# A change to a kernel

A Trainium2 kernel in raw Bass. Each change is traced through the code before it is run; then its result is given, and at the end why.

## The inputs

From the reference program:

~~~python
D_MODEL = 1024
BATCH = 1
SEQ = 1024
DEPTH = 2
DEC_BATCH = 8
DEC_SEQ = 16
PAST_LEN = 1024
CHUNK = 64
N_A = DEPTH // 2
N_B = DEPTH - N_A
HGRN_EXPAND = 128
A_WIDTH = D_MODEL
A_HEADS = A_WIDTH // HGRN_EXPAND
A_DK = HGRN_EXPAND
A_DV = A_WIDTH // A_HEADS
B_HEADS = 16
Q_LORA = 512
KV_LORA = 256
NOPE_DIM = 128
ROPE_DIM = 64
B_DV = 128
B_WIDTH = B_HEADS * B_DV
Q_BLOCK = 128
ROPE_BASE = 10000.0
EPS = 1e-6
NEG_INF = -1e30
ATTN_SCALE = (NOPE_DIM + ROPE_DIM) ** -0.5
ALPHA = (2 * DEPTH) ** 0.25
BETA = (8 * DEPTH) ** -0.25
kernel_name = 'hybrid_hgrn2_mla_yoco_stream_step'
_drawn_inputs = setup_inputs
def setup_inputs(seed: int = 0) -> dict:
    key = jax.random.key(seed)
    ks = jax.random.split(key, 20)
    nrm = lambda k, shp, s: jax.random.normal(k, shp, jnp.float32) * s
    return {
        'x_prompt': nrm(ks[0], (BATCH, SEQ, D_MODEL), 1.0),
        'x_sample': nrm(ks[1], (DEC_BATCH, DEC_SEQ, D_MODEL), 1.0),
        'state_hgrn': nrm(ks[2], (N_A, DEC_BATCH, A_HEADS, A_DK, A_DV), 0.5),
        'cache_ckv': nrm(ks[3], (DEC_BATCH, PAST_LEN, KV_LORA), 1.0),
        'cache_krope': nrm(ks[4], (DEC_BATCH, PAST_LEN, ROPE_DIM), 1.0),
        'w_in_a': nrm(ks[5], (N_A, D_MODEL, 4 * A_WIDTH), D_MODEL ** -0.5),
        'lb_gamma': nrm(ks[6], (N_A + 1, A_WIDTH), 0.1),
        'a_norm_g': 1.0 + nrm(ks[7], (N_A, A_DV), 0.02),
        'w_out_a': nrm(ks[8], (N_A, A_WIDTH, D_MODEL), BETA * A_WIDTH ** -0.5),
        'w_dkv': nrm(ks[9], (D_MODEL, KV_LORA + ROPE_DIM), D_MODEL ** -0.5),
        'kv_norm_g': 1.0 + nrm(ks[10], (KV_LORA,), 0.02),
        'w_uk': nrm(ks[11], (KV_LORA, B_HEADS, NOPE_DIM), KV_LORA ** -0.5),
        'w_uv': nrm(ks[12], (KV_LORA, B_HEADS, B_DV), KV_LORA ** -0.5),
        'w_in_b': nrm(ks[13], (N_B, D_MODEL, Q_LORA + B_WIDTH), D_MODEL ** -0.5),
        'q_norm_g': 1.0 + nrm(ks[14], (N_B, Q_LORA), 0.02),
        'w_uq': nrm(ks[15], (N_B, Q_LORA, B_HEADS * (NOPE_DIM + ROPE_DIM)), Q_LORA ** -0.5),
        'w_out_b': nrm(ks[16], (N_B, B_WIDTH, D_MODEL), BETA * B_WIDTH ** -0.5),
        'ln_g': 1.0 + nrm(ks[17], (DEPTH, D_MODEL), 0.02),
        'ln_b': nrm(ks[18], (DEPTH, D_MODEL), 0.02),
    }
def setup_inputs(seed=0):
    import zlib
    import numpy as np
    out = dict(_drawn_inputs(seed))
    spreads = {}
    factors = {'cache_ckv': 5.324,
     'cache_krope': 8.0,
     'a_norm_g': 8.0,
     'kv_norm_g': 2.73,
     'w_uk': 3.165,
     'q_norm_g': 8.0,
     'w_uq': 2.881}
    for name, (base, spread) in spreads.items():
        noise = np.random.default_rng([zlib.crc32(name.encode()), seed]).standard_normal(out[name].shape)
        drawn = base * np.exp(spread * noise) if base else spread * noise
        out[name] = jnp.asarray(drawn.astype(out[name].dtype))
    for name, factor in factors.items():
        out[name] = (out[name] * factor).astype(out[name].dtype)
    return out
~~~

## The kernel

This version passes the check below. Parts that the changes do not touch are left out, as marked.

~~~python
from contextlib import ExitStack
import numpy as np
import concourse.bass as bass
from concourse import mybir
F32 = mybir.dt.float32
F32R = mybir.dt.float32r
I32 = mybir.dt.int32
ACT = mybir.ActivationFunctionType
ALU = mybir.AluOpType
AX = mybir.AxisListType
P = 128
D = 1024
KD = D // P
SEQ, NSEQ, SLEN, PAST = 1024, 8, 16, 1024
T = SEQ + NSEQ * SLEN
# ... lines 16 to 22 left out
HEADS, QL, KVL, RD, NOPE, DV = 16, 512, 256, 64, 128, 128
QD = NOPE + RD
# ... lines 25 to 90 left out
def phase_mixer_a(nc, k, x_all):
# ... lines 92 to 94 left out
    with ExitStack() as ctx:
# ... lines 96 to 124 left out
        on = m.sb("a_on", [4, P])
# ... lines 126 to 166 left out
        block = ctx.enter_context(nc.Block())
# ... lines 168 to 172 left out
        def heads(eng, body):
            body(0, True, False)
            body(1, True, True)
            with eng.Fori(2, AH - 1) as h:
# ... lines 177 to 179 left out
        def step_out(eng, s, h):
            if s in ("S0", "S1"):
                eng.wait_ge(state_step, h * NPB + (4 * int(s[1]) + 4 - NPB))
            else:
                eng.wait_ge(out_of[s], h)
# ... lines 185 to 194 left out
        def _(sp):
# ... lines 196 to 200 left out
            def body(h, proj, gla):
# ... lines 202 to 206 left out
                if proj:
# ... lines 208 to 236 left out
            heads(sp, body)
# ... lines 238 to 240 left out
        def _(pe):
# ... lines 242 to 321 left out
            def body(h, proj, gla):
                if not proj:
# ... lines 324 to 350 left out
            heads(pe, body)
        @block.scalar
        def _(act):
# ... lines 354 to 373 left out
            def body(h, proj, gla):
                if proj and not (isinstance(h, int) and h == 0):
# ... lines 376 to 384 left out
                if proj:
# ... lines 386 to 394 left out
                if proj:
# ... lines 396 to 412 left out
                if proj:
# ... lines 414 to 420 left out
                    for i, (dst, src, sc) in enumerate(((kdec, nz, 1.0), (kin, bm, -1.0), (qin, bm, 1.0), (qex, bb, 1.0))):
# ... lines 422 to 424 left out
            heads(act, body)
        @block.gpsimd
        def _(pool):
# ... lines 428 to 432 left out
            def body(h, proj, gla):
# ... lines 434 to 451 left out
                if proj:
# ... lines 453 to 463 left out
            heads(pool, body)
        @block.vector
        def _(dve):
# ... lines 467 to 489 left out
            def body(h, proj, gla):
# ... lines 491 to 543 left out
                if proj and not (isinstance(h, int) and h == 0):
# ... lines 545 to 554 left out
                if proj:
# ... lines 556 to 572 left out
                if proj:
# ... lines 574 to 595 left out
                if proj:
# ... lines 597 to 615 left out
            heads(dve, body)
def token_tiles(eng, body):
    body(0, 0, False, False)
    body(1, 1, True, False)
    with eng.Fori(1, NT // 2) as pair:
# ... lines 621 to 625 left out
class Arena:
    def __init__(self, nc, *regions):
        self.nc, self.regions = nc, [list(r) for r in regions]
    def take(self, name, shape, dt=F32):
        n = 4
        for s in shape:
            n *= s
        return self.nc.alloc_sbuf_tensor_at(name, [P] + list(shape), dt, offset=self.reserve(n))
    def reserve(self, n):
        n = (n + 31) // 32 * 32
        region = next(r for r in self.regions if r[0] + n <= r[1])
        region[0] += n
        return region[0] - n
# ... lines 639 to 650 left out
KEPT = 2 * 4 * T + 2 * 2 * SEQ + 2 * SEQ
NCOL = (QL + HEADS * DV) // P
NCQ = QL // P
KV = KVL + RD
def middle_programs(nc, k, m, kept_at, heads):
# ... lines 656 to 665 left out
    first = Arena(nc, (kept_at, kept_at + size))
    w_h = first.take("m_w_h", [nk, D], F32R)
    w_l = first.take("m_w_l", [nk, D], F32R)
    w_raw = Arena(nc, (kept_at + size // 2, kept_at + size)).take("m_w_raw", [nk, D])
    cq_at = kept_at + 4 * 4 * T
    kept = Arena(nc, (kept_at, kept_at + 4 * KEPT))
    k.cq_h = kept.take("cq_h", [4, T], F32R)
    cq_raw = Arena(nc, (cq_at, cq_at + 4 * 4 * T)).take("m_cq_raw", [4, T])
# ... lines 674 to 676 left out
    col_at, kvw_at, stage_at = heads.weights_at - 4 * KD * P * 4, heads.weights_at, heads.stage_at
    few = Arena(nc, (kept_at + size, col_at))
# ... lines 679 to 692 left out
    col = Arena(nc, (col_at, kvw_at))
    c_h = col.take("m_c_h", [2, KD, P], F32R)
    c_l = col.take("m_c_l", [2, KD, P], F32R)
    c_raw = Arena(nc, (kvw_at - 2 * KD * P * 4, kvw_at)).take("m_c_raw", [2, KD, P])
    key = Arena(nc, (kvw_at, stage_at))
    kvw_h = key.take("m_kvw_h", [KD, KV], F32R)
    kvw_l = key.take("m_kvw_l", [KD, KV], F32R)
    kvw_raw = Arena(nc, (stage_at - KD * KV * 4, stage_at)).take("m_kvw_raw", [KD, KV])
    acts_at = nc.sbuf_top
    early = Arena(nc, (stage_at, acts_at))
    g_h = early.take("m_g_h", [2, nk, P], F32R)
    g_l = early.take("m_g_l", [2, nk, P], F32R)
    g_raw = Arena(nc, (stage_at + 2 * nk * P * 4, acts_at)).take("m_g_raw", [2, nk, P])
# ... lines 706 to 708 left out
    late = Arena(nc, (stage_at + STAGE * 4, acts_at), (kept_at + 4 * KEPT, kept_at + size))
    sg = late.take("m_sg", [2, T])
    sums = late.take("m_sums", [T])
    rs_row = late.take("m_rs_row", [T])
    rt = late.take("m_rt", [2, 2, half])
    sq = late.take("m_sq", [KVL])
    cn = late.take("m_cn", [2, KVL])
    krn = late.take("m_krn", [2, 2, RD])
    kvg = late.take("m_kvg", [KVL])
# ... lines 718 to 732 left out
    gate_stored = [m.sem(f"m_gate_stored{i}") for i in range(2)]
# ... lines 734 to 736 left out
     ch_ready, cl_ready, c_done, cq_out, sums_step, sig_done, gate_out, kv_loaded, kvh_ready, kvl_ready,
     ss_done, ms9_ready, rs9_ready, rep_ready, spread, spread_out, cq_scaled, cq_high, cq_low,
     kv_done, kms_done, krs_step, c_ready, rope_step, kr_ready, turned_k, th_k, tl_k) = (
        m.sem(f"m_{s}") for s in ("first_high first_low wh_ready wl_ready gh_ready gl_ready y_done sum_done stats_done mv_done "
                                  "rstd_step norm_done x_ready turned th_done tl_done const_set gain_done "
                                  "ch_ready cl_ready c_done cq_out sums_step sig_done gate_out kv_loaded kvh_ready kvl_ready "
                                  "ss_done ms9_ready rs9_ready rep_ready spread spread_out cq_scaled cq_high cq_low "
                                  "kv_done kms_done krs_step c_ready rope_step kr_ready turned_k th_k tl_k").split())
    block = Programs()
    def columns_free(eng, i):
        if i < NCQ:
# ... lines 748 to 753 stand in the diff
    @block.sync
    def _(sp):
        def load_columns(i):
            if i >= 2:
                sp.wait_ge(c_done, i - 1)
            sp.dma_start(c_raw[:, i % 2], w_cols[:, :, i * P:(i + 1) * P]).then_inc(c_loaded[i % 2], 16)
        for i in range(nk):
            if i % GP == 0:
                sp.dma_start(g_raw[:, 0, i:i + GP], og_tiles[:, i:i + GP, 0:P]).then_inc(first_loaded[i // GP], 16)
            sp.dma_start(w_raw[:, i], w_rows[i]).then_inc(w_loaded[i], 16)
        sp.dma_start(g_raw[:, 1], og_tiles[:, :, P:2 * P]).then_inc(g_loaded[1], 16)
# ... lines 765 to 772 left out
        def store_gate(j):
            sp.wait_ge(gate_out, j + 1)
            sp.dma_start(d["scratch_gate"][j], sg[:, j % 2]).then_inc(gate_stored[j % 2], 16)
# ... lines 776 to 778 left out
            sp.wait_ge(c_ready, t + 1)
            sp.dma_start(ckv, cn[:, t % 2]).then_inc(kv_stored[t % 2], 16)
            sp.wait_ge(kr_ready, t + 1)
            sp.dma_start(kr, krn[:, t % 2, 0]).then_inc(kv_stored[t % 2], 16)
        for i in range(NCOL):
            if i + 2 < NCOL:
                load_columns(i + 2)
            j = i - 1 - NCQ
            if j >= 0:
                store_gate(j)
                if behind_gate(j)[1] is not None:
# ... lines 790 to 799 stand in the diff
    def _(pool):
        nc.gpsimd.memset(mhalf[:], -0.5).then_inc(const_set, 1)
        nc.gpsimd.memset(eps[:], EPS).then_inc(const_set, 1)
        nc.gpsimd.memset(ones[:], 1.0).then_inc(const_set, 1)
        pool.wait_ge(const_set, 3)
        pool.dma_start(gain[:], ln_g.partition_broadcast(P)).then_inc(ln_loaded, 16)
        pool.dma_start(shift[:], ln_b.partition_broadcast(P)).then_inc(ln_loaded, 16)
        pool.dma_start(cos[:].rearrange("p a b -> p (a b)"), d["cos_nat"]).then_inc(const_loaded, 16)
        pool.dma_start(sin[:].rearrange("p a b -> p (a b)"), d["sin_nat"]).then_inc(const_loaded, 16)
        with nc.allow_non_contiguous_dma(reason="2 KB of gains, once"):
            pool.dma_start(qg[:], d["q_norm_g"][0].rearrange("(a p) -> p a", p=P)).then_inc(const_loaded, 16)
# ... lines 811 to 841 left out
    def _(pe):
# ... lines 843 to 888 left out
        def spread_rows(tiles, b):
            for n, t in enumerate(tiles):
# ... lines 891 to 913 left out
        for j in range(HEADS):
# ... lines 915 to 934 left out
    def _(act):
# ... lines 936 to 982 left out
        def column_tile(i):
# ... lines 984 to 990 left out
            else:
# ... lines 992 to 994 left out
                else:
                    act.wait_ge(gate_stored[j % 2], 16 * (j // 2))
# ... lines 997 to 1009 left out
        for j in range(HEADS):
# ... lines 1011 to 1027 left out
            if 12 <= j < 15:
                heads.split_high(act, 2 * (j - 12))
                heads.split_high(act, 2 * (j - 12) + 1)
    @block.vector
    def _(dve):
# ... lines 1033 to 1133 left out
        for j in range(HEADS):
            column_tile(NCQ + j)
            if j == 0:
                dve.wait_ge(ss_done, 1)
                nc.vector.tensor_scalar(ms9[:], bank[:, 6, 0:NT], 1.0 / QL, EPS, ALU.mult, ALU.add).then_inc(ms9_ready, 1)
# ... lines 1139 to 1149 left out
            if 12 <= j < 15:
                heads.split_low(dve, 2 * (j - 12))
                heads.split_low(dve, 2 * (j - 12) + 1)
    def bank_free(pe, b):
        if b < 3:
            pe.wait_ge(gate_out, HEADS - 1)
        elif b < 6:
            pe.wait_ge(gate_out, HEADS)
# ... lines 1158 to 1162 left out
    block.w_loaded, block.x_loaded, block.stored = w_loaded, x_loaded, stored
    block.S = dict(wh_ready=wh_ready, wl_ready=wl_ready, first_high=first_high, first_low=first_low, gh_ready=gh_ready, gl_ready=gl_ready,
                   y_done=y_done, sum_done=sum_done, stats_done=stats_done, mv_done=mv_done, rstd_step=rstd_step, norm_done=norm_done,
                   x_ready=x_ready, gain_done=gain_done)
    return block
PAIRS = HEADS // 2
QB = SEQ // P
GQ = 2 * P
ORDER = [(0, 0), (0, 2), (0, 1), (0, 3), (1, 0), (1, 2), (1, 1), (1, 3)]
NG = len(ORDER)
STAGE = 4 * 2 * QD + 4 * GQ
UNITS = 2 * NG
# ... lines 1175 to 1178 left out
    e, g = ORDER[G]
    return e, 2 * g + half, g
TSTEPS = [(u, i, min(4, 2 * place_of(u)[2] + 2 - i)) for u in range(UNITS)
          for i in range(1 - unit(u)[1], 2 * place_of(u)[2] + 2, 4)]
PROJ = ["QA0", "QA1", "KA0", "KA1", "QA2", "R0", "R1", "R2", "V0", "V1", "UT", "V2", "V3",
        "KB0", "QB0", "KB1", "QB1", "QB2", "QL"]
NP = len(PROJ)
PLACE = {"R1": 0, "R2": 2, "V0": 3, "V1": 4, "V2": 5, "V3": 6}
FIRST_PLACE = {"QA0": 0, "KA0": 2, "KA1": 3, "QA2": 4, "R0": 5}
HIGH_COUNT = {s: sum(x[0] != "R" for x in PROJ[:i + 1]) for i, s in enumerate(PROJ)}
HIGHS = HIGH_COUNT[PROJ[-1]]
# ... lines 1190 to 1197 stand in the diff
PIECES = [2 * QD] * 4 + [2 * GQ] * 2
WPARTS = len(PIECES)
def heads_programs(nc, k, m, kept_at):
    d = k.d
    block = Programs()
    ends = nc.sbuf_top + 2 * KD * T * 4
    size = 2 * KD * D * 4
    block.weights_at = weights_at = kept_at + size + FEW + 4 * KD * P * 4
    block.stage_at = stage_at = weights_at + 2 * STAGE * 4
    fixed = Arena(nc, (weights_at, stage_at + STAGE * 4))
    big = Arena(nc, (kept_at + 4 * KEPT, weights_at), (stage_at + STAGE * 4, ends))
    OUK, OUV, WW = 4 * 2 * QD, 4 * 2 * QD + 2 * GQ, STAGE
    w_h = fixed.take("h_w_h", [WW], F32R)
    w_l = fixed.take("h_w_l", [WW], F32R)
    k.stage = w_raw = fixed.take("h_w_raw", [WW])[:]
    v_h, v_l = big.take("h_v_h", [QB, GQ], F32R), big.take("h_v_l", [QB, GQ], F32R)
# ... lines 1214 to 1224 stand in the diff
    pt_h = [big.take(f"h_pt_h{i}", [n, GQ], F32R) for i, n in enumerate(PLACES)]
    pt_l = [big.take(f"h_pt_l{i}", [n, GQ], F32R) for i, n in enumerate(PLACES)]
    qr = big.take("h_qr", [2, P])
    mx = big.take("h_mx", [PB, 1])
    rsum = big.take("h_rsum", [PB, 1])
    bank = k.bank
    names = ("uq_loaded ukv_loaded zeroed wh_ready wl_ready table_loaded proj_done proj_high proj_out rope_step rope_sum rq_high rq_out s_done masked max_done "
             "exp_done inv_done scale_go p_ready t_done t_high t_out pv_done o_out ql_stored qr_stored qs_ready").split()
    S = {n: m.sem("h_" + n) for n in names}
    gate_loaded = [m.sem(f"h_gate_loaded{i}") for i in range(2)]
    og_stored = [m.sem(f"h_og_stored{i}") for i in range(2)]
# ... lines 1236 to 1249 left out
    def last_turn(u):
        return max(i for i, (uu, _, _) in enumerate(TSTEPS) if uu == u) + 1
# ... lines 1252 to 1254 left out
    def rope_part(tg, i, n=1):
        at = (tg % 2) * 4 * TG + i * TG
# ... lines 1257 to 1259 left out
    def pairs(eng, body):
        body(0, True, False)
        with eng.Fori(1, PAIRS - 1) as pr:
# ... lines 1263 to 1275 left out
    def load_table(sp, i):
        sp.dma_start((cos, sin)[i][:], d[("cos_t", "sin_t")[i]]).then_inc(S["table_loaded"], 16)
    block.load_first, block.load_table = load_first, load_table
    @block.sync
    def _(sp):
# ... lines 1281 to 1287 left out
        def body(pr, first, last):
# ... lines 1289 to 1292 left out
            for g in range(NG):
                sp.wait_ge(S["o_out"], pr * 8 + g + 1)
                e, qg = ORDER[g]
                sp.dma_start(rows("scratch_og", pr, e)[:, GQ * qg:GQ * qg + GQ], gate[:, g % 2]).then_inc(og_stored[g % 2], 16)
                if g + 2 < NG:
                    load_gate(pr, g + 2, False)
                if g == 2:
                    sp.wait_ge(S["proj_out"], pr * NP + NP)
                    sp.dma_start(d["scratch_ql"][bass.ds(pr, 1)].rearrange("o p t -> p (o t)"), flat(qlat[:])).then_inc(S["ql_stored"], 16)
                    sp.dma_start(d["scratch_qr"][bass.ds(pr, 1)].rearrange("o p t -> p (o t)"), flat(qr[0:RD])).then_inc(S["qr_stored"], 16)
                if g == 4 and last:
                    sp.wait_ge(S["ql_stored"], 16 * PAIRS)
                    sp.wait_ge(S["qr_stored"], 16 * PAIRS)
                    k.samples.load_first(sp)
# ... lines 1307 to 1320 stand in the diff
                pool.sem_inc(S["scale_go"], 1)
                nc.gpsimd.tensor_scalar(weights_of(u), weights_of(u), rsum[:, u % PB], None, ALU.mult).then_inc(S["p_ready"], 1)
                if last and u == 10:
# ... lines 1324 to 1330 stand in the diff
        def W(v, a, c):
            return v(w_h)[:, a, c], v(w_l)[:, a, c]
        def proj(pr, s, first):
            i, b = STEP[s], place(s, first)
            earlier = [j for j in range(i) if place(PROJ[j], first) == b]
            if s == "QA0":
                pe.wait_ge(S["wl_ready"], pr * WPARTS + 4)
            if s == "KA0":
                pe.wait_ge(S["wl_ready"], pr * WPARTS + WPARTS)
            if earlier:
                pe.wait_ge(S["proj_out"], pr * NP + earlier[-1] + 1)
            elif first:
                k.bank_free(pe, b)
            elif b == 1:
                pe.wait_ge(S["proj_out"], pr * NP)
            elif b < 4:
                pe.wait_ge(S["exp_done"], pr * UNITS - 1 + b // 2)
            else:
                pe.wait_ge(S["t_out"], pr * len(TSTEPS))
            if s == "QL":
                pe.wait_ge(S["qs_ready"], pr * 2 + 2)
                for j in range(4):
                    e, a = j // 2, j % 2
                    mm = nc.tensor.matmul(bank[:, b, j * P:j * P + P], ukt[:, e, a * P:a * P + P], qs[:, e], start=True, stop=True)
            elif s[0] in "QR":
                tg = int(s[-1])
                cols = slice(tg * TG, tg * TG + TG)
                for a in range(4):
                    if s[0] == "R":
                        left = W(uq, a, slice(2 * NOPE, 2 * QD))
                    else:
                        o = NOPE * (s[1] == "B")
                        left = W(uq, a, slice(o, o + NOPE))
                    mm = product(nc, bank[:, b, 0:TG], left, (k.cq_h[:, a, cols], k.cq_l[:, a, cols]), a == 0, a == 3)
            elif s == "UT":
                for j in range(4):
                    e, a = j // 2, j % 2
                    mm = nc.tensor.transpose(bank[:, b, j * P:j * P + P], uk(w_raw)[:, a, e * P:e * P + P], k.ident[:])
            elif s[0] == "K":
                o, cols = P * (s[1] == "B"), slice(BANK * int(s[2]), BANK * int(s[2]) + BANK)
                for a in range(2):
                    mm = product(nc, bank[:, b], W(uk, a, slice(o, o + P)), (k.ct_h[:, a, cols], k.ct_l[:, a, cols]), a == 0, a == 1)
            else:
                for j in range(2):
                    cols = slice((2 * int(s[1]) + j) * P, (2 * int(s[1]) + j) * P + P)
                    for a in range(2):
                        mm = product(nc, bank[:, b, j * GQ:j * GQ + GQ], (k.ct_h[:, a, cols], k.ct_l[:, a, cols]), W(uv, a, slice(0, GQ)), a == 0, a == 1)
            mm.then_inc(S["proj_done"], 1)
        def scores(pr, u):
            e, qb, g = place_of(u)
            if u < 2:
                pe.wait_ge(S["proj_out"], pr * NP + STEP[("R1", "V0")[u]] + 1)
            else:
                pe.wait_ge(S["exp_done"], pr * UNITS + u - 1)
            if u in (0, 1, 5):
                pe.wait_ge(S["rq_out"], pr * 3 + (1, 2, 3)[min(u, 2)])
            if u in (8, 9, 13):
                pe.wait_ge(S["proj_out"], pr * NP + STEP[{8: "QB0", 9: "QB1", 13: "QB2"}[u]] + 1)
# ... lines 1389 to 1391 left out
            for c in range(n // w):
                out, kc = bank[:, 2 * (u % 2) + c, 0:w], slice(c * w, c * w + w)
                product(nc, out, (qn_h[:, e, q], qn_l[:, e, q]), (kt_h[:, e, kc], kt_l[:, e, kc]), True, False)
                nc.tensor.matmul(out, rq[:, e, q], k.kr_l[:, kc], start=False, stop=False)
                mm = nc.tensor.matmul(out, rq[:, e, q], k.kr_h[:, kc], start=False, stop=True)
            mm.then_inc(S["s_done"], 1)
        def turn(pr, u):
            e, qb, g = place_of(u)
            pe.wait_ge(S["p_ready"], pr * UNITS + u + 1)
            for i, (uu, place, w) in enumerate(TSTEPS):
# ... lines 1402 to 1426 left out
        for s in PROJ[:NE] + ["R0", "R1", "R2"]:
            proj(0, s, True)
        pe.wait_ge(S["zeroed"], 4)
        def body(pr, first, last):
            proj(pr, "V0", first)
            scores(pr, 0)
            for s in ("V1", "UT", "V2", "V3"):
                proj(pr, s, first)
            scores(pr, 1)
            scores(pr, 2)
            for u in range(UNITS):
                if u in BESIDE and not (last and BESIDE[u][1]):
                    s, n = BESIDE[u]
                    proj(pr + n, s, first and not n)
                if u + 3 < UNITS:
# ... lines 1442 to 1458 stand in the diff
            act.wait_ge(S["uq_loaded"], pr * 64 + 64)
            if not (isinstance(pr, int) and pr == 0):
                act.wait_ge(S["proj_done"], pr * NP - 1)
        if i == 4:
            act.wait_ge(S["ukv_loaded"], pr * 32 + 32)
        round_high(nc, piece(w_h, i), piece(w_raw, i)).then_inc(S["wh_ready"], 1)
    @block.scalar
    def _(act):
        def proj(pr, s, first):
            i, b = STEP[s], bank[:, place(s, first)]
# ... lines 1469 to 1474 stand in the diff
                    nc.scalar.copy(qr[0:RD], rope_sums(tg)[:, :, SEQ - 2 * TG:TG])
                nc.scalar.activation(rq[0:RD, :, tg * TG:tg * TG + TG], rope_sums(tg), ACT.Identity, scale=SCALE).then_inc(S["rq_high"], 1)
                return
            act.wait_ge(S["proj_done"], pr * NP + i + 1)
            if s == "UT":
                nc.scalar.copy(flat(ukt[:]), b).then_inc(S["proj_high"], 1)
            elif s == "QL":
                if not first:
                    act.wait_ge(S["ql_stored"], pr * 16)
                nc.scalar.copy(flat(qlat[:]), b).then_inc(S["proj_high"], 1)
            elif s[0] == "Q":
                e, tg = "AB".index(s[1]), int(s[2])
                if tg == 2:
                    nc.scalar.copy(qs[:, e], b[:, SEQ - 2 * TG:TG]).then_inc(S["qs_ready"], 1)
                nc.scalar.activation(qn_h[:, e, tg * TG:tg * TG + TG], b[:, 0:TG], ACT.Identity, scale=SCALE).then_inc(S["proj_high"], 1)
            elif s[0] == "K":
                e, c = "AB".index(s[1]), int(s[2])
                round_high(nc, kt_h[:, e, c * BANK:(c + 1) * BANK], b).then_inc(S["proj_high"], 1)
            else:
                c = int(s[1])
                round_high(nc, flat(v_h[:, 2 * c:2 * c + 2]), b).then_inc(S["proj_high"], 1)
        def exp(pr, u):
            act.wait_ge(S["max_done"], pr * UNITS + u + 1)
# ... lines 1498 to 1502 left out
        def turned(pr, u):
            for i, (uu, place, w) in enumerate(TSTEPS):
# ... lines 1505 to 1511 left out
                round_high(nc, pt_h[G % 2][:, place:place + w, q], bank[:, 4 + i % TB, 0:w * P].rearrange("p (a q) -> p a q", a=w)).then_inc(S["t_high"], 1)
        for s in PROJ[:NE] + ["R0", "R1", "R2"]:
            proj(0, s, True)
        for x in (pt_h[0], pt_h[1], pt_l[0], pt_l[1]):
            nc.scalar.activation(x[:, 0, 0:P], k.ident[:], ACT.Identity, scale=0.0).then_inc(S["zeroed"], 1)
        def body(pr, first, last):
            proj(pr, "V0", first)
            exp(pr, 0)
            for s in ("V1", "UT", "V2", "V3"):
                proj(pr, s, first)
# ... lines 1522 to 1536 stand in the diff
                for s in ("R0", "R1", "R2"):
                    proj(pr + 1, s, False)
            else:
                k.samples.first_keys_high(act)
        pairs(act, body)
    def split_low(dve, pr, i):
        dve.wait_ge(S["wh_ready"], pr * WPARTS + i + 1)
        round_low(nc, piece(w_l, i), piece(w_raw, i), piece(w_h, i)).then_inc(S["wl_ready"], 1)
    @block.vector
    def _(dve):
        def rope(pr, tg, first):
            i = STEP[f"R{tg}"]
            dve.wait_ge(S["proj_done"], pr * NP + i + 1)
            x = bank[:, place(f"R{tg}", first), 0:TG]
            cols = slice(tg * TG, tg * TG + TG)
            nc.vector.tensor_tensor(rope_part(tg, 0), x, cos[:, cols], ALU.mult)
            for a, b in ((0, 32), (32, 0), (64, 96), (96, 64)):
                last = nc.vector.tensor_tensor(rope_part(tg, 1)[b:b + 32], x[a:a + 32], sin[a:a + 32, cols], ALU.mult)
            last.then_inc(S["rope_step"], 1)
            dve.wait_ge(S["rope_step"], pr * 3 + tg + 1)
            dve.sem_inc(S["proj_out"], 1)
        def rope_low(pr, tg):
            dve.wait_ge(S["rq_high"], pr * 3 + tg + 1)
            c = slice(tg * TG, tg * TG + TG)
            scaled_low(rq[RD:P, :, c], rope_sums(tg), rq[0:RD, :, c]).then_inc(S["rq_out"], 1)
        def scaled_low(out, x, high):
            return nc.vector.scalar_tensor_tensor(out=out, in0=x, scalar=SCALE, in1=high.bitcast(F32), op0=ALU.mult, op1=ALU.subtract)
        def proj(pr, s, first):
            i, b = STEP[s], bank[:, place(s, first)]
            dve.wait_ge(S["proj_high"], pr * HIGHS + HIGH_COUNT[s])
            if s in ("UT", "QL"):
                dve.sem_inc(S["proj_out"], 1)
            elif s[0] == "Q":
                e, tg = "AB".index(s[1]), int(s[2])
                at = (slice(None), e, slice(tg * TG, tg * TG + TG))
                scaled_low(qn_l[at], b[:, 0:TG], qn_h[at]).then_inc(S["proj_out"], 1)
            elif s[0] == "K":
                e, c = "AB".index(s[1]), int(s[2])
                at = (slice(None), e, slice(c * BANK, (c + 1) * BANK))
                round_low(nc, kt_l[at], b, kt_h[at]).then_inc(S["proj_out"], 1)
            else:
                c = int(s[1])
                round_low(nc, flat(v_l[:, 2 * c:2 * c + 2]), b, flat(v_h[:, 2 * c:2 * c + 2])).then_inc(S["proj_out"], 1)
        def largest(pr, u):
            dve.wait_ge(S["s_done"], pr * UNITS + u + 1)
# ... lines 1582 to 1584 left out
            dve.wait_ge(S["masked"], pr * UNITS + u + 1)
            if u >= PB:
                dve.wait_ge(S["exp_done"], pr * UNITS + u - PB + 1)
            nc.vector.tensor_reduce(mx[:, u % PB], scores_of(u), AX.X if n <= BANK else AX.XY, ALU.max, negate=True).then_inc(S["max_done"], 1)
        def inverted(pr, u):
            dve.wait_ge(S["exp_done"], pr * UNITS + u + 1)
            nc.vector.reciprocal(rsum[:, u % PB], rsum[:, u % PB]).then_inc(S["inv_done"], 1)
        def turned(pr, u):
            for i, (uu, place, w) in enumerate(TSTEPS):
                if uu != u:
                    continue
                dve.wait_ge(S["t_high"], pr * len(TSTEPS) + i + 1)
                G, half = unit(u)
                at = (slice(None), slice(place, place + w), slice(half * P, half * P + P))
                round_low(nc, pt_l[G % 2][at], bank[:, 4 + i % TB, 0:w * P].rearrange("p (a q) -> p a q", a=w), pt_h[G % 2][at]).then_inc(S["t_out"], 1)
        def gated(pr, G):
            dve.wait_ge(S["pv_done"], pr * NG + G + 1)
            dve.wait_ge(gate_loaded[G % 2], pr * 64 + 16 * (G // 2) + 16)
            nc.vector.tensor_tensor(gate[:, G % 2], value_out(G), gate[:, G % 2], ALU.mult).then_inc(S["o_out"], 1)
        for s in PROJ[:NE]:
            proj(0, s, True)
# ... lines 1606 to 1618 stand in the diff
            for s in ("V1", "UT", "V2", "V3"):
                proj(pr, s, first)
            inverted(pr, 0)
            largest(pr, 1)
            inverted(pr, 1)
            largest(pr, 2)
            for u in range(UNITS):
                if u + 2 < UNITS:
# ... lines 1627 to 1652 stand in the diff
            pe.wait_ge(S["proj_out"], PAIRS * NP)
        elif b < 4:
            pe.wait_ge(S["exp_done"], PAIRS * UNITS - 1 + b // 2)
        elif b < 7:
            pe.wait_ge(S["t_out"], PAIRS * len(TSTEPS))
        else:
            pe.wait_ge(S["o_out"], PAIRS * NG)
    block.bank_free = bank_free
    block.S, block.og_stored = S, og_stored
    block.split_high = lambda act, i: split_high(act, 0, i)
    block.split_low = lambda dve, i: split_low(dve, 0, i)
# ... lines 1664 to 1666 left out
KC = 352
KPAD = 3 * KC
QS = HEADS * SLEN
TURNS = ["W1", "W4", "W2", "W3", "K0", "K1", "K2", "K3", "K4", "K5", "K6", "W0"]
BEFORE = TURNS[:4]
NKT = 7
NCP = 3
def samples_programs(nc, k, m, kept_at, heads):
    d = k.d
    block = Programs()
    kr_at = kept_at + 4 * (KEPT - 2 * SEQ)
    tables_end = heads.tables_at + 8 * T
# ... lines 1679 to 1684 stand in the diff
    ct_h[0], ct_l[0] = early.take("s_ct_h0", [2, KPAD], F32R), early.take("s_ct_l0", [2, KPAD], F32R)
    kt_h[0], kt_l[0] = early.take("s_kt_h0", [KPAD], F32R), early.take("s_kt_l0", [KPAD], F32R)
    q_h, q_l = early.take("s_q_h", [2, 2, QS], F32R), early.take("s_q_l", [2, 2, QS], F32R)
    kr_raw = early.take("s_kr_raw", [2, KB + 1, 2, RD])
    c_raw1 = early.take("s_c_raw1", [KB + 1, KVL])
    ql_raw = spare.take("s_ql_raw", [HEADS, 2, P])
    rq = spare.take("s_rq", [2, QS], F32R)
    qr_raw = Arena(nc, (heads.tables_at, tables_end)).take("s_qr_raw", [HEADS, P])
    c_raw = [k.stage[:, 0:(KB + 1) * KVL].rearrange("p (j e) -> p j e", e=KVL), c_raw1[:]]
    c_h, c_l = late.take("s_c_h", [2, KB + 1, KVL], F32R), late.take("s_c_l", [2, KB + 1, KVL], F32R)
    block.middle_at = late.regions[0][0]
    ct_h[1], ct_l[1] = late.take("s_ct_h1", [2, KPAD], F32R), late.take("s_ct_l1", [2, KPAD], F32R)
# ... lines 1697 to 1703 stand in the diff
    rsum = late.take("s_rsum", [2, 1])
    bank = k.bank
    uv = flat(ql_raw[:].rearrange("p h a t -> p h (a t)")).rearrange("p (a e) -> p a e", a=2)
    names = ("q_loaded uv_loaded zeroed qh_ready ql_ready s_done masked max_done exp_done inv_done p_ready t_done t_high t_out "
             "o_done o_out ch_ready cl_ready uv_done uv_out og_stored").split()
    S = {n: m.sem("s_" + n) for n in names}
    c_loaded = [m.sem(f"s_c_loaded{i}") for i in range(2)]
    kr_loaded = [m.sem(f"s_kr_loaded{i}") for i in range(2)]
    cache_loaded = m.sem("s_cache_loaded")
    def turns(i):
        if not isinstance(i, int):
# ... lines 1715 to 1720 left out
        at = NKT + len(turns(0)) - len(TURNS) + TURNS.index(x)
        return i * len(TURNS) + at, 6 + at % 2
    def seqs(eng, body):
        body(0, 0, True, False)
        body(1, 1, False, False)
        with eng.Fori(1, NSEQ // 2 - 1) as pair:
# ... lines 1727 to 1745 left out
    block.load_first = load_first
# ... lines 1747 to 1761 left out
    block.store_values = store_values
# ... lines 1763 to 1767 left out
    block.zero_first = zero_first
    @block.gpsimd
    def _(pool):
        pool.wait_ge(heads.S["pv_done"], PAIRS * NG)
        pool.wait_ge(heads.S["o_out"], PAIRS * NG)
        for x in (ct_h[1][:, :, KS:], ct_l[1][:, :, KS:], kt_h[1][:, KS:], kt_l[1][:, KS:], pt_h[:, KB], pt_l[:, KB]):
            nc.gpsimd.memset(x.bitcast(F32), 0.0).then_inc(S["zeroed"], 1)
    def turn_bank(pe, n, at):
        if isinstance(n, int) and n <= NKT:
            heads.bank_free(pe, at)
# ... lines 1778 to 1797 left out
    block.turn_first = turn_first
    @block.tensor
    def _(pe):
        def turn_weights(j, i, n, at):
            b = turn_bank(pe, n, at)
            pe.wait_ge(S["p_ready"], i * 2 + (1 if j < 2 else 2))
# ... lines 1804 to 1824 left out
        def scores(i, par, qt, beside):
            q = slice(qt * P, qt * P + P)
            for n, c in enumerate((1, 2, 0) if qt == 0 else (0, 1, 2)):
# ... lines 1828 to 1832 left out
                nc.tensor.matmul(out, rq[:, par, q], kt_l[par][:, kc], start=False, stop=False)
                mm = nc.tensor.matmul(out, rq[:, par, q], kt_h[par][:, kc], start=False, stop=True)
                if n == 2:
                    mm.then_inc(S["s_done"], 1)
                if beside[n]:
                    turn(beside[n], i, par)
        def values(i, par, beside):
# ... lines 1840 to 1845 left out
            for n in range(6):
# ... lines 1847 to 1852 left out
                if beside:
                    turn(beside[n], i + 1, 1 - par)
        def body(i, par, first, last):
# ... lines 1856 to 1868 left out
            beside = ["K2", "K3", "K4", "K5", "K6", "W0"]
            if first:
                for x in beside:
                    turn(x, i, par)
            else:
                values(i - 1, 1 - par, beside)
# ... lines 1875 to 1891 left out
    block.project_values = project_values
    def step_columns(i):
        return slice(i * SLEN, i * SLEN + SLEN) if isinstance(i, int) else bass.ds(i * SLEN, SLEN)
    def q_high(act, i, par):
# ... lines 1896 to 1898 left out
        for a in range(2):
            nc.scalar.activation(q_h[:, par, a].rearrange("p (h l) -> p h l", h=HEADS), ql_raw[:, :, a, cols], ACT.Identity, scale=SCALE)
        nc.scalar.activation(rq[0:RD, par].rearrange("p (h l) -> p h l", h=HEADS), qr_raw[0:RD, :, cols], ACT.Identity, scale=SCALE).then_inc(S["qh_ready"], 1)
# ... lines 1902 to 1918 left out
    block.first_queries_high, block.first_keys_high = first_queries_high, first_keys_high
    @block.scalar
    def _(act):
# ... lines 1922 to 1954 left out
        def normed(i, qt):
            act.wait_ge(S["inv_done"], i * 2 + qt + 1)
            nc.scalar.activation(p[:, qt], p[:, qt], ACT.Identity, scale=rsum[:, qt]).then_inc(S["p_ready"], 1)
        def result(i):
            act.wait_ge(S["o_done"], i + 1)
            for a in range(2):
                o = nc.scalar.copy(olat[:, a, :, step_columns(i)], bank[:, 0, a * QS:a * QS + QS].rearrange("p (h l) -> p h l", h=HEADS))
# ... lines 1962 to 1993 left out
    def q_low(dve, i, par):
        dve.wait_ge(S["qh_ready"], i + 1)
        cols = step_columns(i)
        for a in range(2):
            v = lambda x: x[:, par, a].rearrange("p (h l) -> p h l", h=HEADS)
            scaled_low(v(q_l), ql_raw[:, :, a, cols], v(q_h))
        r = lambda rows: rq[rows, par].rearrange("p (h l) -> p h l", h=HEADS)
# ... lines 2001 to 2019 left out
    block.first_queries_low, block.first_keys_low = first_queries_low, first_keys_low
# ... lines 2021 to 2081 left out
    block.gate_values = gate_values
    block.S = S
    block.spare_at, block.late_at, block.kr_at = heads.weights_at, tables_end, kr_at
    return block
def output_programs(nc, k, m, kept_at, middle, heads, samples):
    d = k.d
    nk, first_tiles, GP, ahead, later = HEADS, 3, 4, 7, 11
    w_rows = d["w_out_b"][0].rearrange("(a p) e -> a p e", p=P)
    og_tiles = d["scratch_og"].rearrange("h p t -> p h t")
    def row(x, t):
        return d[x][t]
    block = Programs()
    ends = nc.sbuf_top + 2 * KD * T * 4
# ... lines 2095 to 2101 stand in the diff
        both = nc.alloc_sbuf_tensor_at(name, [P, 2] + shape, F32R, offset=at)
        raw = nc.alloc_sbuf_tensor_at(name + "_raw", [P] + shape, F32, offset=at + size // 2)
        return both[:, 0], both[:, 1], raw[:]
    w = [split_pair(first, f"o_w{i}", [D], w_bytes) for i in range(ahead)]
    g = [split_pair(second, f"o_g{i}", [GP, first_tiles, P], g_bytes) for i in range(2)]
    g += [split_pair(third, f"o_g{i}", [GP, first_tiles, P], g_bytes) for i in range(2, nk // GP)]
    w += [split_pair(third, f"o_w{i}", [D], w_bytes) for i in range(ahead, nk)]
    x = [third.take(f"o_x{i}", [D]) for i in range(2)]
    gain = third.take("o_gain", [D])
    shift = third.take("o_shift", [D])
    stats = third.take("o_stats", [2, 6])
    mv = third.take("o_mv", [2])
    rstd = third.take("o_rstd", [1])
    mhalf = third.take("o_mhalf", [1])
    eps = third.take("o_eps", [1])
    idle = third.take("o_idle", [1])
# ... lines 2118 to 2137 left out
    def _(sp):
        sp.wait_ge(samples.S["s_done"], 2 * NSEQ)
        for s in heads.og_stored:
            sp.wait_ge(s, 64 * PAIRS)
        for i in range(ahead):
            if i == 0:
                load_group(sp, 0)
            if i == 4:
                sp.wait_ge(samples.S["cl_ready"], NCP * NSEQ)
                sp.wait_ge(samples.S["ql_ready"], NSEQ)
                load_group(sp, 1)
            load_row(sp, i)
        sp.wait_ge(samples.S["o_out"], NSEQ)
# ... lines 2151 to 2155 left out
        samples.store_values(sp)
        sp.wait_ge(samples.S["og_stored"], 64)
# ... lines 2158 to 2173 left out
    def _(pool):
        pool.wait_ge(samples.S["og_stored"], 64)
# ... lines 2176 to 2188 left out
    def _(pe):
# ... lines 2190 to 2199 left out
        for kt in range(nk):
            pe.wait_ge(first_low, F0 + kt // GP + 1)
            pe.wait_ge(wl_ready, W0 + kt + 1)
            for t in range(first_tiles):
                if kt == 0 and t == first_tiles - 1:
                    pe.wait_ge(samples.S["o_out"], NSEQ)
                columns(t, kt)
            if kt == 3:
                for j in range(4):
                    samples.project_values(pe, j)
        for t in range(first_tiles, NT):
# ... lines 2211 to 2213 left out
            for kt in range(nk):
                if t == first_tiles and kt % GP == 0:
                    pe.wait_ge(next_low, kt // GP + 1)
                    if kt == 0:
                        pe.wait_ge(samples.S["uv_out"], 4)
# ... lines 2219 to 2264 left out
    def _(dve):
# ... lines 2266 to 2288 left out
        for i in range(nk):
# ... lines 2290 to 2292 left out
            if i == ahead - 1:
                samples.gate_values(dve)
# ... lines 2295 to 2305 left out
    block.first_high = first_high_rows
# ... lines 2307 to 2311 left out
SCRATCH = {"scratch_o": (AH, P, T), "scratch_x": (NT, P, D), "scratch_gate": (HEADS, P, T), "scratch_og": (HEADS, P, T),
           "scratch_ql": (PAIRS, P, 4 * P), "scratch_qr": (PAIRS, RD, 2 * P)}
def encoder(nc, d):
# ... lines 2315 to 2320 left out
    with nc.sbuf_tensor("ident", [P, P], F32) as k.ident:
        with ExitStack() as low:
            with ExitStack() as acts:
                k.act_h, k.act_l = keep(acts, "act", [KD, T], "right")
                phase_mixer_a(nc, k, lambda t: d["x"][t])
                with ExitStack() as ctx:
# ... lines 2327 to 2329 left out
                    heads = heads_programs(nc, k, m, kept_at)
                    middle = middle_programs(nc, k, m, kept_at, heads)
                    k.samples = samples = samples_programs(nc, k, m, kept_at, heads)
                    k.output = output = output_programs(nc, k, m, kept_at, middle, heads, samples)
                    block = ctx.enter_context(nc.Block())
                    @block.sync
                    def _(sp):
                        middle.on_sync(sp)
                        heads.on_sync(sp)
                        samples.on_sync(sp)
                        output.on_sync(sp)
                    @block.gpsimd
                    def _(pool):
                        middle.on_gpsimd(pool)
                        heads.on_gpsimd(pool)
                        samples.on_gpsimd(pool)
                        output.on_gpsimd(pool)
                    @block.tensor
                    def _(pe):
                        middle.on_tensor(pe)
                        heads.on_tensor(pe)
                        samples.on_tensor(pe)
                        output.on_tensor(pe)
                    @block.scalar
                    def _(act):
                        middle.on_scalar(act)
                        heads.on_scalar(act)
                        samples.on_scalar(act)
                        output.on_scalar(act)
                    @block.vector
                    def _(dve):
                        middle.on_vector(dve)
                        heads.on_vector(dve)
                        samples.on_vector(dve)
# ... lines 2364 to 2379 left out
~~~

## The check

Each version is built for the chip and then run in the instruction-level simulator with its race detector on. The run must end, and the outputs must be finite and agree with the reference within bounds. A version can fail by a data race, a semaphore race, a deadlock, NaN or inf, wrong values, a read of memory that it has not written, or a refusal by the build. The simulator fills memory that was never written with NaN and refuses most reads of bytes that still belong to an earlier tile.

## Change 1, to the kernel above

~~~diff
--- before.py
+++ after.py
@@ -748,6 +748,10 @@
             eng.wait_ge(cq_out, i + 1)
         else:
             eng.wait_ge(gate_out, i - NCQ + 1)
+    def gates_stored(eng):
+        for s in gate_stored:
+            eng.wait_ge(s, 16 * (HEADS // 2))
+    k.gates_stored = gates_stored
     def behind_gate(j):
         t = j - 3
         return (t - 1 if 0 <= t - 1 < NPB else None), (t if 0 <= t < NT else None)
@@ -790,10 +794,11 @@
                     store_kv(behind_gate(j)[1])
                 if j == 8:
                     heads.load_first(sp)
+                if j == 10:
+                    heads.load_table(sp, 0)
+                    heads.load_table(sp, 1)
         store_gate(HEADS - 1)
-        for i, s in enumerate(gate_stored):
-            sp.wait_ge(s, 16 * (HEADS // 2))
-            heads.load_table(sp, i)
+        gates_stored(sp)
         sp.wait_ge(kv_stored[0], 32 * ((NT + 1) // 2))
         sp.wait_ge(kv_stored[1], 32 * (NT // 2))
     @block.gpsimd
@@ -1190,8 +1195,9 @@
 STEP = {name: i for i, name in enumerate(PROJ)}
 PB = 4
 TB = 3
-BESIDE = {0: ("KB0", 0), 1: ("QB0", 0), 2: ("KB1", 0), 3: ("QB1", 0), 5: ("QB2", 0), 7: ("QL", 0),
-          9: ("QA0", 1), 10: ("QA1", 1), 11: ("KA0", 1), 12: ("KA1", 1), 13: ("QA2", 1)}
+BESIDE = {0: ("KB0", 0), 1: ("QB0", 0), 2: ("KB1", 0), 3: ("QB1", 0), 4: ("QB2", 0), 6: ("QL", 0),
+          9: ("QA0", 1), 10: ("QA1", 1), 11: ("KA0", 1), 12: ("KA1", 1), 13: ("QA2", 1), 14: ("R0", 1), 15: ("R1", 1)}
+SPLITS = {5: (0, 1), 6: (2, 3), 7: (4, 5)}
 NE = 5
 def place(s, first):
     return FIRST_PLACE[s] if first and s in FIRST_PLACE else PLACE.get(s, 1)
@@ -1214,11 +1220,11 @@
     gate = big.take("h_gate", [2, GQ])
     ukt = big.take("h_ukt", [2, KVL])
     qlat = big.take("h_qlat", [4, P])
+    rq = big.take("h_rq", [2, T], F32R)
     cos, sin = big.take("h_cos", [T]), big.take("h_sin", [T])
-    block.tables_at = stage_at + STAGE * 4
+    block.tables_at = stage_at + STAGE * 4 + 8 * T
     qs = big.take("h_qs", [2, P])
     qn_h, qn_l = big.take("h_qn_h", [2, T], F32R), big.take("h_qn_l", [2, T], F32R)
-    rq = big.take("h_rq", [2, T], F32R)
     kt_h, kt_l = big.take("h_kt_h", [2, SEQ], F32R), big.take("h_kt_l", [2, SEQ], F32R)
     p = big.take("h_p", [PB, SEQ])
     PLACES = [max(2 * g + 2 for i, (e, g) in enumerate(ORDER) if i % 2 == slot) for slot in range(2)]
@@ -1307,14 +1313,16 @@
         pairs(sp, body)
     @block.gpsimd
     def _(pool):
-        def rope_adds(pr):
+        def rope_adds(pr, first):
             for tg in range(NTG):
                 pool.wait_ge(S["rope_step"], pr * 3 + tg + 1)
+                if tg == 0 and not first:
+                    pool.wait_ge(S["p_ready"], pr * UNITS)
                 for e in range(2):
                     rows = slice(e * RD, (e + 1) * RD)
                     done = nc.gpsimd.tensor_tensor(rope_sums(tg)[:, e], rope_part(tg, 0)[rows], rope_part(tg, 1)[rows], ALU.add)
                 done.then_inc(S["rope_sum"], 1)
-        rope_adds(0)
+        rope_adds(0, True)
         def body(pr, first, last):
             for u in range(UNITS):
                 pool.wait_ge(S["inv_done"], pr * UNITS + u + 1)
@@ -1324,7 +1332,7 @@
                     pool.wait_ge(S["proj_out"], PAIRS * NP)
                     k.samples.zero_first(pool)
             if not last:
-                rope_adds(pr + 1)
+                rope_adds(pr + 1, False)
         pairs(pool, body)
     @block.tensor
     def _(pe):
@@ -1442,17 +1450,13 @@
                     scores(pr, u + 3)
                 if u >= 4 and u % 4 < 2:
                     values(pr, u // 4 * 2 - 2 + u % 2, first)
-                if u == UNITS - 1 and not last:
-                    proj(pr + 1, "R0", False)
                 turn(pr, u)
+            if not last:
+                proj(pr + 1, "R2", False)
             values(pr, NG - 2, first)
-            if not last:
-                proj(pr + 1, "R1", False)
-            else:
+            if last:
                 k.samples.turn_first(pe)
             values(pr, NG - 1, first)
-            if not last:
-                proj(pr + 1, "R2", False)
         pairs(pe, body)
     def split_high(act, pr, i):
         if i == 0:
@@ -1469,6 +1473,8 @@
             if s[0] == "R":
                 tg = int(s[1])
                 act.wait_ge(S["rope_sum"], pr * 3 + tg + 1)
+                if first and tg == 0:
+                    k.gates_stored(act)
                 if tg == 2:
                     if not first:
                         act.wait_ge(S["qr_stored"], pr * 16)
@@ -1522,15 +1528,15 @@
             exp(pr, 1)
             exp(pr, 2)
             for u in range(UNITS):
-                if u in BESIDE and not (last and BESIDE[u][1]):
+                if u in BESIDE and BESIDE[u][0][0] != "R" and not (last and BESIDE[u][1]):
                     s, n = BESIDE[u]
                     proj(pr + n, s, first and not n)
+                if u in SPLITS and not last:
+                    for i in SPLITS[u]:
+                        split_high(act, pr + 1, i)
                 if u + 3 < UNITS:
                     exp(pr, u + 3)
                 turned(pr, u)
-                if 6 <= u < 9 and not last:
-                    split_high(act, pr + 1, 2 * (u - 6))
-                    split_high(act, pr + 1, 2 * (u - 6) + 1)
                 if last and u == 13:
                     k.samples.first_queries_high(act)
             if not last:
@@ -1606,13 +1612,13 @@
         dve.wait_ge(S["table_loaded"], 32)
         rope(0, 0, True)
         rope(0, 1, True)
-        def ropes_end(pr, first):
+        def rope_third(pr, first):
             rope_low(pr, 0)
             dve.wait_ge(S["rq_out"], pr * 3 + 1)
             rope(pr, 2, first)
-            rope_low(pr, 1)
-            rope_low(pr, 2)
-        ropes_end(0, True)
+        rope_third(0, True)
+        rope_low(0, 1)
+        rope_low(0, 2)
         def body(pr, first, last):
             proj(pr, "V0", first)
             largest(pr, 0)
@@ -1627,26 +1633,29 @@
                     inverted(pr, u + 2)
                 if u in BESIDE and not (last and BESIDE[u][1]):
                     s, n = BESIDE[u]
-                    proj(pr + n, s, first and not n)
+                    if s[0] == "R":
+                        rope(pr + 1, int(s[1]), False)
+                    else:
+                        proj(pr + n, s, first and not n)
                 if u + 3 < UNITS:
                     largest(pr, u + 3)
                 if u >= 4 and u % 4 < 2:
                     gated(pr, u // 4 * 2 - 2 + u % 2)
+                if u in SPLITS and not last:
+                    for i in SPLITS[u]:
+                        split_low(dve, pr + 1, i)
                 turned(pr, u)
-                if 6 <= u < 9 and not last:
-                    split_low(dve, pr + 1, 2 * (u - 6))
-                    split_low(dve, pr + 1, 2 * (u - 6) + 1)
                 if last and u == 13:
                     k.samples.first_queries_low(dve)
             gated(pr, NG - 2)
             if not last:
-                rope(pr + 1, 0, False)
+                rope_third(pr + 1, False)
             else:
                 k.samples.first_keys_low(dve)
             gated(pr, NG - 1)
             if not last:
-                rope(pr + 1, 1, False)
-                ropes_end(pr + 1, False)
+                rope_low(pr + 1, 1)
+                rope_low(pr + 1, 2)
         pairs(dve, body)
     def bank_free(pe, b):
         if b == 1:
@@ -1679,6 +1688,7 @@
     ends = nc.sbuf_top + 2 * KD * T * 4
     early = Arena(nc, (kept_at, kr_at))
     late = Arena(nc, (tables_end, ends), (kr_at, heads.weights_at))
+    beside = Arena(nc, (heads.tables_at - 8 * T, heads.tables_at))
     spare = Arena(nc, (heads.weights_at, heads.stage_at))
     ct_h, ct_l, kt_h, kt_l = [None] * 2, [None] * 2, [None] * 2, [None] * 2
     block.first_rows_at = kept_at
@@ -1697,7 +1707,7 @@
     kt_h[1], kt_l[1] = late.take("s_kt_h1", [KPAD], F32R), late.take("s_kt_l1", [KPAD], F32R)
     block.middle_end = late.regions[0][0]
     pt_h, pt_l = late.take("s_pt_h", [KB + 1, QS], F32R), late.take("s_pt_l", [KB + 1, QS], F32R)
-    p = late.take("s_p", [2, KPAD])
+    p = beside.take("s_p", [2, KPAD])
     olat = late.take("s_olat", [2, HEADS, P])
     gate = Arena(nc, (heads.tables_at, tables_end)).take("s_gate", [HEADS, P])
     mx = late.take("s_mx", [2, 1])
@@ -2095,7 +2105,7 @@
     w_bytes, g_bytes = 8 * D, 8 * GP * first_tiles * P
     first = Arena(nc, (kept_at, samples.kr_at), (heads.stage_at, heads.stage_at + 4 * STAGE))
     second = Arena(nc, (samples.middle_at, samples.middle_end))
-    third = Arena(nc, (samples.late_at, samples.middle_at), (samples.middle_end, ends), (samples.kr_at, heads.weights_at), (heads.weights_at, heads.stage_at),
+    third = Arena(nc, (heads.tables_at - 8 * T, heads.tables_at), (samples.late_at, samples.middle_at), (samples.middle_end, ends), (samples.kr_at, heads.weights_at), (heads.weights_at, heads.stage_at),
                   (heads.tables_at, heads.tables_at + 8 * T))
     def split_pair(arena, name, shape, size):
         at = arena.reserve(size)
~~~

### Trace

1. Hunks in order.
 - Middle: `gates_stored` waits both `gate_stored` at 128 and is published as `k.gates_stored`. The table loads move to j == 10.
 - `BESIDE`: QB2 5→4, QL 7→6, with R0 and R1 of the next pair at 14 and 15. `SPLITS` is new at 5, 6, 7.
 - `rq` is taken before cos/sin, and `tables_at` rises by 8*T.
 - Pool: `rope_adds` gains a `p_ready` wait.
 - PE: R0 and R1 move into `BESIDE` (banks 1 and 0), and R2 (bank 2) precedes `values(NG - 2)`.
 - Act: `gates_stored` before the first `rq` write; R skipped in BESIDE; splits moved.
 - DVE: `rope` in BESIDE, `rope_third`, splits moved.
 - Samples: `beside` arena, `p` there. Output: `third` gains a 9216-byte region.

2. Layout of heads. The first region of `big` is 4096 + FEW + 16384 bytes. v_h and v_l take 16384, and gate, ukt and qlat 2048 each. The old `tables_at` equals the start of region two, so under 4608 bytes remained for cos. `rq` (2*1152*4 = 9216) therefore also goes to region two, at its start, and cos begins at +9216 = 8*T. The new `tables_at` is exact. The heads total is unchanged, and kt, p and pt keep their addresses.

3. What lies under `rq`? Middle's `late` starts at `stage_at + STAGE * 4`, and its first tensor is `sg` (2*1152*4 = 9216), exactly the bytes of `rq`. The gate stores read `sg`. The first writer of `rq` is Act's R0, after `k.gates_stored(act)`. Each slot is stored eight times, 16*8 = 128 = 16*(HEADS//2). DVE's `rope_low` writes the rest after `rq_high`. `k.gates_stored` is set when `middle_programs` runs, before `on_scalar` emits Act's heads code. Closed.

4. What lies under cos/sin? They now cover `sums` and `rs_row` (4608 each), loaded at j == 10 after `store_gate(10)`, which waits `gate_out` 11. These rows serve the cq normalisation, whose `ss_done` step is at DVE j == 0. The last reader of `rs_row` is left out; with cq work beginning at j == 0, ten tiles lie between. Nothing printed shows a late reader.

5. What lies under qn? qn_h now begins at least 18432 bytes into region two, where qn_l was, over sq and possibly cn, and past `acts_at`. Act writes it after `proj_done` of QA0. PE issues QA0 after `bank_free` (`gate_out` 16, or 15 for banks below 3) and `wl_ready` 4. DVE gives that count at j = 12 and 13, after its kv tiles (t = j - 3 ≤ 8, j ≤ 11), so DVE's own work here is ordered. For cn, the last key stores have a printed completion wait only on SP. Which of these small tensors fall in this region depends on left-out sizes. DVE wrote these same bytes as qn_l before, at the same step of the program, so exposure does not visibly grow, but this is not a full proof.

6. PSUM and counts on PE. TSTEPS and the `rq_out` tests (u = 0, 1, 5) put even u on groups g = 0, 1 (at most 512 keys, bank 0) and odd u on banks 2 and 3. Bank 1 belongs to the projections.
 - R0 at u = 14, bank 1: waits `proj_out` (pr+1)*19 + 5, so QA2, done by DVE at u = 13.
 - R1 at u = 15, bank 0: waits `exp_done` 16(pr+1) - 1, so exp of u = 14, the last bank 0 user.
 - R2, bank 2: waits 16(pr+1), so exp of 15.
 - UT of the next pair, bank 1: waits `proj_out` through R0.
 The PROJ order R0, R1, R2, V0 still holds on PE and DVE, so `proj_done` and `proj_out` count as before. QB2 at 4 and QL at 6 keep their order; QL's `qs_ready` 2*pr + 2 comes from Act at u = 4.

7. Rope scratch. `at = (tg % 2) * 4 * TG + i * TG` with TG = 384 gives parts at elements 0..767 and 1536..2303. The buffer's name is left out. If it is `p` (four slots of 1024), tg 0 at DVE u = 14 touches slots 0 and 1, units 12 and 13; DVE has passed `turned(13)`, whose `t_high` follows PE's transposes. tg 1 at u = 15 touches slots 1 and 2 after `turned(14)`. tg 2 reuses tg 0's place after `rope_low(pr, 0)` and its `rq_out` wait, and `rq_high` proves Pool's adds read the parts. The added Pool wait `p_ready, pr * UNITS` with pr+1 is sixteen per pair, and makes earlier Pool scaling complete before adds that cross partitions. The Trainium skill says consecutive Pool instructions are no barrier between cores; that wait covers the new early `rope_step`.

8. Deadlock at the pair's end? PE: turn(15), R2, values(6), values(7). DVE: turned(15), gated(6), rope_third, gated(7), rope_low 1 and 2. Act: turned(15), R0, R1, R2. Pool: p_ready(15), then adds. rope_third needs `rq_high` of R0: Act needs `rope_sum` 1, Pool needs `p_ready` 16 and rope 0; all are earlier. Its `rope(…, 2)` needs R2, before values(6) on PE. Act's R2 needs the third sum, given after rope 2. No cycle. In the last pair, R entries have n = 1 and are skipped.

9. Splits. `split_high` i = 0 waits `proj_done` 19(pr+1) - 1, everything but QL. QB2 is issued at PE u = 4, and Act reaches the split at u = 5. QL reads ukt and qs, not the weights. DVE follows `wh_ready`. Both placements precede QA0 of the next pair at u = 9. Closed.

10. Samples' `p`: 2*1056*4 = 8448 fits 9216. Act writes it after a samples score, which follows all heads scores on PE, where matmuls complete in program order. PE reads of `rq` are over. `late` loses 9216 and sheds 8448. Its tensors total about 97 KB (KB = 8). Heads needs region two to be at least 94208, so with 18432 before `tables_end` and 62208 for c, ct and kt, at least 13568 remain there: pt_h 9216 fits. The other region is 28672 + FEW ≥ 30720: pt_l 9216 and olat 16384 fit.

11. In that placement olat would span kr_at + 9216..25600, over heads' `gate[:, 0]` at 24576. With p at kr_at earlier it would reach 24832, touching only columns 64 and up of the last head; now results from sequence 0 write there. Is store g = 6 finished? The printed `og_stored` wait is in output's SP; samples' SP and Act waits before `result` are left out. The overlap existed in part for sequences 4 to 7, so an ordering may exist, but it is unproved for sequence 0. The time gap is a whole samples step.

12. Output `third`: one w pair (8192) fits the new region, over `s_p`, loaded after `samples.S["o_out"]` NSEQ. With the smaller tail, row 10 may move to kr_at..+8192, over pt_l, idle by then and below olat. Rows from 11 are `later`. Nine w pairs and the four 4096-byte tensors still find places.

13. Weighing. No certain failure was found: counts, banks and chains agree. The open points are olat over the heads gate (a possible data race), cn under qn_h, and the early table load over `rs_row`. The riskiest new access shown is `rq` over `sg`, closed by `k.gates_stored(act)`. The forecast is a pass, with a data race as the main alternative.

Verdict before the run: it passes the check (chance of passing: 70 in 100).

### Result

The version passed the check. It also gave the right result on a Trainium2 chip.

## Why change 1 passed

A near version failed with a data race:

~~~text
RaceCondition: Serialization hazard (Pool instruction with Q7 core 4 reading SBUF partitions 64-79 then Pool instruction with Q7 core 0 reading SBUF partitions 64-79): the earlier instruction is Pool instruction #195 and engine Pool is only synchronized with Pool instructions through #193 when the current instruction issues; two Q7 cores both reading, or both writing, the same 16 SBUF partitions at the same time can corrupt data and hang the Pool engine (seen on trn2 hardware). Make the Pool engine wait for the earlier instruction's completion before it issues the current one.
Earlier instruction:
[cut]
~~~

From that version to this one:

~~~diff
--- before.py
+++ after.py
@@ -1314,12 +1314,14 @@
     @block.gpsimd
     def _(pool):
-        def rope_adds(pr):
+        def rope_adds(pr, first):
             for tg in range(NTG):
                 pool.wait_ge(S["rope_step"], pr * 3 + tg + 1)
+                if tg == 0 and not first:
+                    pool.wait_ge(S["p_ready"], pr * UNITS)
                 for e in range(2):
                     rows = slice(e * RD, (e + 1) * RD)
                     done = nc.gpsimd.tensor_tensor(rope_sums(tg)[:, e], rope_part(tg, 0)[rows], rope_part(tg, 1)[rows], ALU.add)
                 done.then_inc(S["rope_sum"], 1)
-        rope_adds(0)
+        rope_adds(0, True)
         def body(pr, first, last):
             for u in range(UNITS):
@@ -1331,5 +1333,5 @@
                     k.samples.zero_first(pool)
             if not last:
-                rope_adds(pr + 1)
+                rope_adds(pr + 1, False)
         pairs(pool, body)
     @block.tensor
~~~

The weakest place is on Pool. `BESIDE` now lets DVE call `rope(pr + 1, 0, False)` at u = 14, so `rope_step` can reach the next pair's count before Pool has finished scaling units 14 and 15.

Previously that rope followed `gated(pr, NG - 2)`. It waits for `pv_done` of values that PE issues after `turn(pr, 15)`, and that turn waits for `p_ready` of unit 15. So the old rope wait already implied that all scaling was complete.

The scaling covers all partitions, so core 4 reads 64-79. The add with e = 1 starts at partition 64, where Q7 cores are counted from the operand's start, so core 0 reads 64-79. The near version lacks only `pool.wait_ge(S["p_ready"], pr * UNITS)`. Its message names cores 4 and 0 on 64-79 and Pool synchronised only through #193; #195 must be the scaling of unit 14 or 15: only an instruction that starts at partition 0 and passes partition 64 gives 64-79 to core 4, and DVE's `turned(13)` already proves the scalings through unit 13. The added wait, 16 for the second pair, makes every earlier scaling complete first.

The deciding rule, that two cores both reading the same 16 partitions is a hazard, comes from the message. The Trainium skill's GPSIMD page adds that consecutive Pool instructions are no barrier between cores.

The trace in hindsight. The forecast was right. Step 7 decided it: "that wait covers the new early `rope_step`". It gave the missing barrier between cores, but not that the e = 1 add's cores count from partition 64.

The recounted figures hold: at least 18432 for qn_h (1024 more if `qs` does not fit the first region, which depends on FEW, not printed; either way it is where qn_l was), 62208 for c, ct and kt, 13568 left, and 24576 for the gate offset.

Steps 4, 5 and 11 left doubts on `rs_row`, cn and olat over the heads gate. The pass shows no race there in the simulator, and the chip gave the right result; the ordering lines for `rs_row` and olat stay unprinted. Step 6's unit-to-group mapping and step 7's scratch buffer rest on left-out lines.

To carry over. When work that a Pool instruction waits for is moved earlier on another engine, check whether that wait also proved an earlier Pool instruction complete, above all where operands start at different partitions and so give the same 16 partitions to different Q7 cores.
